# A change to a kernel

A Trainium2 kernel in Tile. Each change is traced through the code before it is run; then its result is given, and at the end why.

## The inputs

From the reference program:

~~~python
D_MODEL = 1024
BATCH = 1
SEQ = 2048
DEPTH = 1
D_INNER = D_MODEL
HEAD_DIM = 64
N_HEADS = D_INNER // HEAD_DIM
N_MIXERS = 2
GRID_W = 64
NA_ROWS = 8
NA_COLS = 16
NA_QBLOCK = 16
NA_KBLOCK = NA_QBLOCK + NA_COLS
DIL_PAIRS = ((128, 1), (512, 4), (2048, 16))
N_DIL_GROUPS = len(DIL_PAIRS)
RMS_EPS = 1e-6
NEG_INF = -1e30
kernel_name = "hybrid_natten_dilated_encoder"
_drawn_inputs = setup_inputs
def setup_inputs(seed: int = 0) -> dict:
    key = jax.random.key(seed)
    ks = jax.random.split(key, 10)
    f32 = jnp.float32
    n_in_a = 4 * D_INNER
    n_in_b = (3 * N_DIL_GROUPS + 1) * D_INNER
    return {
        "x": jax.random.normal(ks[0], (BATCH, SEQ, D_MODEL), f32),
        "norm_0": 1.0 + 0.02 * jax.random.normal(ks[1], (D_MODEL,), f32),
        "w_in_0": jax.random.normal(ks[2], (D_MODEL, n_in_a), f32) * D_MODEL ** -0.5,
        "rpb_0": 0.02 * jax.random.normal(ks[3], (N_HEADS, 2 * NA_ROWS - 1, 2 * NA_COLS - 1), f32),
        "w_out_0": jax.random.normal(ks[4], (D_INNER, D_MODEL), f32) * D_INNER ** -0.5,
        "norm_1": 1.0 + 0.02 * jax.random.normal(ks[5], (D_MODEL,), f32),
        "w_in_1": jax.random.normal(ks[6], (D_MODEL, n_in_b), f32) * D_MODEL ** -0.5,
        "w_out_1": jax.random.normal(ks[7], (D_INNER, D_MODEL), f32) * D_INNER ** -0.5,
        "norm_f": 1.0 + 0.02 * jax.random.normal(ks[8], (D_MODEL,), f32),
    }
def setup_inputs(seed=0):
    import zlib
    import numpy as np
    out = dict(_drawn_inputs(seed))
    spreads = {}
    factors = {'norm_0': 8.0, 'rpb_0': 24.106, 'norm_f': 8.985}
    for name, (base, spread) in spreads.items():
        noise = np.random.default_rng([zlib.crc32(name.encode()), seed]).standard_normal(out[name].shape)
        drawn = base * np.exp(spread * noise) if base else spread * noise
        out[name] = __import__('jax').numpy.asarray(drawn.astype(out[name].dtype))
    for name, factor in factors.items():
        out[name] = (out[name] * factor).astype(out[name].dtype)
    return out
~~~

## The kernel

This version passes the check below. Parts that the changes do not touch are left out, as marked.

~~~python
from contextlib import ExitStack
import numpy as np
import concourse.bass as bass
import concourse.tile as tile
from concourse import mybir
from concourse._compat import with_exitstack
from concourse.masks import make_identity
F32 = mybir.dt.float32
F32R = mybir.dt.float32r
BF16 = mybir.dt.bfloat16
I32 = mybir.dt.int32
AF = mybir.ActivationFunctionType
OP = mybir.AluOpType
PSUM = bass.MemoryType.PSUM
DRAM = bass.MemoryType.DRAM
S, D, H, HD = 2048, 1024, 16, 64
# ... lines 17 to 22 left out
RES_BUFS, RES_EARLY = 3, 1
# ... lines 24 to 27 left out
TAB_N = [(k1 - k0) * 24 for _, k0, k1 in TABLES]
# ... lines 29 to 48 left out
def build(ctx, tc, x, xr, xt, wg, tab, w_out, n0, nf, out):
# ... lines 50 to 57 left out
    wod = {f: dram.tile([128, 4, 2, 512], F32, name=f"wod{f}") for f in ("T1", "T2", "T3", "T4")}
# ... lines 59 to 61 left out
    one = ctx.enter_context(tc.tile_pool(name="one", bufs=1))
    xs = pool("xs", 32)
    wp = pool("wp", 8)
    raw = pool("raw", 6)
# ... lines 66 to 69 left out
    def vh(shape, dt, nm):
        if not vhalf:
            t = vp([128, 1024], dt, nm)
            vhalf.extend((t[:, :512], t[:, 512:]))
        return vhalf.pop(0)
# ... lines 75 to 79 left out
    ep = pool("ep", 2)
# ... lines 81 to 84 left out
    more = pool("more", 2)
    ev = pool("ev", 8)
    rbp = pool("rbp", 3)
# ... lines 88 to 91 left out
    z = ev([128, 512], BF16, "z")
    nc.vector.memset(z, 0.0)
    zp = bank(512, "zp")
    for _ in range(8):
        nc.tensor.matmul(zp, z[:, :128], z, start=True, stop=True)
    ident = one.tile([128, 128], F32, name="ident")
    make_identity(nc, ident)
# ... lines 99 to 101 left out
    rt = one.tile([128, 16], F32, name="rt")
    rth = one.tile([128, 8], F32, name="rth")
    g0 = one.tile([128, NK], F32, name="g0")
    accs = [one.tile([128, 512], F32, name=f"acc{i}") for i in range(2)]
    nc.scalar.dma_start(g0, n0)
    def rsqrt(y, m, n):
# ... lines 108 to 110 left out
        nc.vector.tensor_scalar(y.bitcast(I32), h, -1, 0x5F3759DF, op0=OP.mult, op1=OP.add)
        for _ in range(3):
            nc.gpsimd.tensor_tensor(a, y, y, OP.mult)
            nc.gpsimd.tensor_tensor(a, a, m, OP.mult)
            nc.gpsimd.tensor_scalar(a, a, -0.5, 1.5, op0=OP.mult, op1=OP.add)
            nc.gpsimd.tensor_tensor(y, y, a, OP.mult)
# ... lines 117 to 120 left out
    def load_item(it):
        kind, a, b = it
        t = raws[it] = raw([128, 512], F32, "raw")
# ... lines 124 to 128 left out
    def use_item(it):
        kind, a, b = it
        state["event"] = clock[0]
        t = raws.pop(it)
        if kind == "w":
# ... lines 134 to 137 left out
            split_to(wh[b][:, :, o:o + 256], wl[b][:, :, o:o + 256], t, None)
        else:
# ... lines 140 to 142 left out
            nc.vector.tensor_tensor(l, t, h.bitcast(F32), OP.subtract)
# ... lines 144 to 150 left out
    def stats(*cs):
        n = 4 * len(cs)
        m = tiny.tile([128, 8], F32, name="m")[:, :n]
        for i, c in enumerate(cs):
            ss = rows.pop(c)
            nc.vector.tensor_tensor(m[:, 4 * i:4 * i + 4], ss[:, 0:8:2], ss[:, 1:8:2], OP.add)
        nc.vector.tensor_scalar(m, m, 1.0 / D, EPS, op0=OP.mult, op1=OP.add)
        y = rt[:, 4 * cs[0]:4 * cs[0] + n]
        rsqrt(y, m, n)
        if cs[0] < 2:
            nc.gpsimd.tensor_scalar(rth[:, 4 * cs[0]:4 * cs[0] + n], y, 0.5, 1.0, op0=OP.mult, op1=OP.mult)
    dgs = {}
# ... lines 163 to 170 stand in the diff
    def spread_rstd(c):
        p = bank(512, "prb")
        h, l = dgs.pop(c)
        nc.tensor.matmul(p, onesr, h, start=True, stop=False)
        nc.tensor.matmul(p, onesr, l, start=False, stop=True)
        rb[c] = rbp([128, 512], F32, "rb")
        if c < 2:
            nc.scalar.activation(lay("k", rb[c]), of("k", p), AF.Copy)
        else:
            nc.scalar.activation(rb[c], p, AF.Copy)
    def reorder_rstd(c):
        t = rbp([128, 512], F32, "rb")
# ... lines 183 to 198 left out
    def load_ahead():
        while state["loaded"] < min(len(items), state["used"] + AHEAD):
            load_item(items[state["loaded"]])
            state["loaded"] += 1
    def consume(n, asked=False, turn=False):
        for _ in range(n):
# ... lines 205 to 214 left out
    def need(it):
        while it in items[state["used"]:]:
# ... lines 217 to 224 left out
    def store(key, lag, f):
        n = len(later)
        while n and later[n - 1][0] > clock[0] + lag:
            n -= 1
        later.insert(n, (clock[0] + lag, key, f))
    def due(n):
        clock[0] += n
        while later and later[0][0] <= clock[0]:
            later.pop(0)[2]()
    written = set()
    def must(*keys):
        assert all(k in written for k in keys), keys
        for n in range(len(later) - 1, -1, -1):
            if later[n][1] in keys:
                for _ in range(n + 1):
                    later.pop(0)[2]()
                break
    def evac(kind, hp, c, p, then):
        tmp = ev([128, 512], F32, "tmp")
        nc.vector.tensor_tensor(lay(kind, tmp), of(kind, p), lay(kind, rb[c]), OP.mult)
        then.append(lambda: give(kind, hp, c, tmp))
    def give(kind, hp, c, t, bank_=False):
        while sum(e[1][0] in "kqg" for e in later) > 1:
            later.pop(0)[2]()
        s = slice(c * 512, c * 512 + 512)
        written.add((kind, hp, c))
        to, at = (lambda o: lay(kind, o), of(kind, t)) if bank_ else (lambda o: o, t)
        if kind == "g":
            sg = ev([128, 512], F32, "sg")
            nc.scalar.activation(to(sg), at, AF.Tanh, scale=0.5)
            nc.vector.scalar_tensor_tensor(to(sg), to(sg), 1.0, at, op0=OP.add, op1=OP.mult)
            store(("g", hp, c), 12, lambda: nc.sync.dma_start(sgd[hp][:, s], sg))
            return
        if bank_:
            t = ev([128, 512], F32, kind)
            nc.scalar.activation(to(t), at, AF.Copy)
        store((kind, hp, c), 12, lambda: nc.sync.dma_start((qd if kind == "q" else kd)[hp][:, s], t))
    def evac_v(u, t, p):
        v = ev([128, 512], F32, "v")
        nc.scalar.activation(v, p, AF.Copy, scale=rth[:, t:t + 1] if t < 8 else 0.5)
        dst = vd[u].rearrange("h n d -> n h d")[t * 128:t * 128 + 128]
        written.add(("v", u, t))
        store(("v", u, t), 8, lambda: nc.sync.dma_start(dst, v.rearrange("p (h d) -> p h d", h=4)))
    order7 = (1, 6, 2, 7, 5, 4, 3)
# ... lines 269 to 281 stand in the diff
        def form(n, P):
            src = A[n, uses[P][0]]
            F[n, P] = t = wp([128, 2, 512], F32R, "f")
            split_to(t[:, 0], t[:, 1], src, HD ** -0.5 if us[n][0] == "q" else None)
        def sum_(n, f):
            a, b, o = {"S1": ("A21", "A22", OP.add), "S2": ("S1", "A11", OP.subtract),
                       "S3": ("A11", "A21", OP.subtract), "S4": ("A12", "S2", OP.subtract)}[f]
            A[n, f] = xp([128, 512], F32, "s") if f in ("S1", "S2") else A[n, {"S3": "A21", "S4": "A12"}[f]]
            nc.vector.tensor_tensor(A[n, f], A[n, a], A[n, b], o)
        def product(n, P):
# ... lines 292 to 295 left out
            x, t = X1[uses[P][1]], F.pop((n, P))
# ... lines 297 to 303 left out
        def keep(n):
            kind = us[n][0]
            U[n, 1] = ep([128, 512], F32, "p1")
            nc.scalar.activation(lay(kind, U[n, 1]), of(kind, B[n, 1]), AF.Copy)
        def add(n, i, P):
            kind = us[n][0]
            U[n, i] = xp([128, 512], F32, "u")
            nc.vector.tensor_tensor(lay(kind, U[n, i]), of(kind, B[n, P]), lay(kind, U[n, 1]), OP.add)
        def out_(n, a, c, P, u, then):
            kind, j = us[n]
            tmp = ev([128, 512], F32, "tmp")
            nc.vector.tensor_tensor(lay(kind, tmp), of(kind, B[n, P]), lay(kind, u), OP.add)
# ... lines 316 to 329 stand in the diff
            if f and n + 1 <= last:
                sum_(n + 1, f)
        def run():
            then = []
            for i, (n, P) in enumerate(seq):
                product(n, P)
                kind, j = us[n]
                now, then = then, []
                if P == 1:
                    keep(n)
                elif P == 6:
                    add(n, "2", 6)
                elif P == 2:
                    if c0 == 0:
                        evac(kind, 2 * j, c0, B[n, 2], then)
                    else:
                        then.append(lambda kind=kind, j=j, p=B[n, 2]: give(kind, 2 * j, c0, p, True))
                elif P == 7:
                    add(n, "3", 7)
                elif P == 5:
                    out_(n, 1, c0 + 1, 5, U[n, "3"], then)
                elif P == 4:
                    out_(n, 1, c0, 4, U[n, 1], then)
                elif P == 3:
                    out_(n, 0, c0 + 1, 3, U[n, "2"], then)
                for f in now:
                    f()
                ahead(i)
                also(n - last, i - 7 * n)
            for f in then:
                f()
        return ahead, run
# ... lines 362 to 364 left out
    def load_x(c0, f, k, to, cols=slice(0, 512)):
        r, c = int(f[1]) - 1, int(f[2]) - 1 + c0
        nc.sync.dma_start(to[:, cols], xt[(4 * r + k) * 128:(4 * r + k + 1) * 128, c * 512 + cols.start:c * 512 + cols.stop])
    def normed(f, c, k, t):
        nc.vector.scalar_tensor_tensor(t, t, gain(f, k), rb[c], op0=OP.mult, op1=OP.mult)
    def split_to(h, l, t, scale):
        if scale is None:
            nc.scalar.activation(h, t, AF.Copy)
            nc.vector.tensor_tensor(l, t, h.bitcast(F32), OP.subtract)
        else:
            nc.scalar.activation(h, t, AF.Copy, scale=scale)
            nc.vector.scalar_tensor_tensor(l, t, scale, h.bitcast(F32), op0=OP.mult, op1=OP.subtract)
    VR, W = {}, {}
    def load_v0(u, a, b, t=None, cols=slice(0, 512), by=nc.sync):
        key = u, a, b
        if key not in VR:
            VR[key] = t or raw([128, 512], F32, "raw")
        o = 512 * b
        by.dma_start(VR[key][:, cols], wg[KINDS["v"] + 2 * u + a, :, o + cols.start:o + cols.stop])
    def split_v(u, a, b, ks=(0, 1), by=None, fresh=True):
        t = VR[u, a, b].rearrange("p (k c) -> p k c", c=256)
        if ks[0] == 0 and (a == 0 if by is None else a == 1) and fresh:
# ... lines 387 to 389 left out
        if by is None:
            nc.scalar.activation(h, t[:, k], AF.Copy)
        else:
            by.tensor_copy(h, t[:, k])
        nc.vector.tensor_tensor(l, t[:, k], h.bitcast(F32), OP.subtract)
# ... lines 395 to 398 left out
    def values_of(X1, u, ts, ks):
        for t in ts:
            if ks[0] == 0:
                ps[t] = bank(512, "pv")
        for k in ks:
            x = X1["B%d%d" % (k // 4 + 1, ts[0] // 4 % 2 + 1)][k % 4]
            h, l = W[u, k // 2][0][:, k % 2], W[u, k // 2][1][:, k % 2]
            for m, (a, b) in enumerate(((x[0], h), (x[0], l), (x[1], h))):
                for t in ts:
# ... lines 408 to 417 left out
    def weights_ahead(k, i):
        b = RW.setdefault(k, {})
        if i == 0:
            t = mkp([128, 3, 512], F32, "raww")
            b.update(zip(("B11", "B12", "B21", "B22"), [t[:, j] for j in range(3)] + [lp([128, 512], F32, "raww")]))
# ... lines 423 to 425 left out
        if 3 <= i <= 6:
            to, x_, y_, o = (("B22", "B22", "B12", OP.subtract), ("B12", "B12", "B11", OP.subtract),
                             ("B11", "B11", "B22", OP.add), ("B21", "B21", "B11", OP.subtract))[i - 3]
            nc.vector.tensor_tensor(b[to], b[x_], b[y_], o)
        if 7 <= i <= 10:
            f, t = (("T2", b["B11"]), ("T3", b["B22"]), ("T1", b["B12"]), ("T4", b["B21"]))[i - 7]
            h, l = ev([128, 512], F32R, "wh"), t.bitcast(F32R)
            split_to(h, l, t, None)
            for m, v in enumerate((h, l)):
                written.add(("wo", k, f, m))
                store(("wo", k, f, m), 6, lambda m=m, v=v: nc.sync.dma_start(wod[f][:, k, m], v.bitcast(F32)))
    X2 = {}
    L2 = {}
    more_rows = {}
    def stage_one():
# ... lines 441 to 447 stand in the diff
              for f in ("B11", "B21", "B22")}
        spot = mkp([128, 3, 512], F32, "spot")
        land = {f: [p([128, 512], F32, "land") for _ in range(4)] for f, p in (("x22", xp), ("x11", vh))}
        land["x12"] = fours(kp, 2, F32)
        land["x12"] += fours(kp, 2, F32)
        sixth = sixths()
        land["x21"] = [spot[:, k] for k in range(3)] + [lp([128, 512], F32, "land")]
        row_at = [rbp([128, 512], F32, "row") for _ in range(3)]
        slots = places_of([(sp, 1)] * 2 + sixth + [(emp, 4)] * 2 + [(kp, 2)] * 2 + [(vh, 1)] * 2 + [(qp, 1)] * 2)
        def load(f, k):
            load_x(0, f, k, land[f][k])
        def split(f, t, k, scale=None):
            if f == "T4":
                X1.setdefault(f, []).append((xs([128, 512], F32R, "h"), xs([128, 512], F32R, "l")))
            elif f[0] == "T":
                X1.setdefault(f, []).append((next(slots), next(slots)))
            split_to(*X1[f][k], t, -1.0 if f == "T3" else scale and gain(scale, k))
        rows_in = {}
        def load_rows(*hs):
            for t, j in hs:
                rows_in[t, j] = row_at.pop(0)
                nc.sync.dma_start(rows_in[t, j], xr[t * 128:t * 128 + 128, 512 * j:512 * j + 512])
        def square_rows(*hs):
# ... lines 471 to 478 stand in the diff
            if m < 8 and i == 2:
                more_rows[m] = xp([128, 512], F32, "row"), xp([128, 512], F32, "row")
                for j in range(2):
                    nc.sync.dma_start(more_rows[m][j], xr[(8 + m) * 128:(9 + m) * 128, 512 * j:512 * j + 512])
            if m < 8 and i == 6:
                for j, t in enumerate(more_rows.pop(m)):
                    square(8 + m, j, t)
                if m in (3, 7):
                    stats(2 + m // 4)
            if (n, i) == (-3, 1):
                diagonal(2)
            if (n, i) == (-3, 3):
                spread_rstd(2)
            if (n, i) == (-3, 5):
                spot2 = mkp([128, 3, 512], F32, "spot")
                L2["x11"] = [spot2[:, k] for k in range(3)] + [lp([128, 512], F32, "land")]
                for k in range(4):
                    load_x(2, "x11", k, L2["x11"][k])
            if (n, i) == (-2, 2):
                L2["x21"] = [xp([128, 512], F32, "land") for _ in range(4)]
                for k in range(4):
                    load_x(2, "x21", k, L2["x21"][k])
# ... lines 501 to 503 left out
            if (n, i) == (-3, 4):
                diagonal(3)
            if n == 0:
                if i == 0:
                    for a, b in ((0, 0), (1, 0), (0, 1)):
                        load_v0(0, a, b)
                    X2["B11"] = [(xs([128, 512], F32R, "h"), xs([128, 512], F32R, "l")) for _ in range(4)]
                    for k in (0, 1):
                        split_to(*X2["B11"][k], L2["x11"][k], None)
                elif i == 1:
                    for a, b in ((1, 1), (0, 2), (1, 2)):
                        load_v0(0, a, b)
                    for k in (2, 3):
                        split_to(*X2["B11"][k], L2["x11"][k], None)
                    split_v(0, 0, 0)
                    split_v(0, 1, 0)
                elif i == 2:
                    X2["B21"] = [(xs([128, 512], F32R, "h"), xs([128, 512], F32R, "l")) for _ in range(4)]
                    split_v(0, 0, 1)
                elif i == 3:
                    split_v(0, 1, 1)
                    L2["x12"] = [vh([128, 512], F32, "land") for _ in range(4)]
                    for k in range(4):
                        load_x(2, "x12", k, L2["x12"][k])
                    for a in range(2):
                        load_v0(0, a, 3)
                elif i in (4, 5):
                    for k in (0, 1) if i == 4 else (2, 3):
                        split_to(*X2["B21"][k], L2["x21"][k], None)
                    if i == 5:
                        split_v(0, 0, 2)
# ... lines 535 to 541 stand in the diff
        nc.scalar.activation(onesr, ones, AF.Copy)
        load_v0(0, 1, 0, cols=parts_[0])
        load_x(0, "x11", 0, land["x11"][0], parts_[1])
        load_v0(0, 0, 0, cols=parts_[1])
        load_v0(0, 1, 0, cols=parts_[1])
        load("x11", 1)
        for b in (1, 2, 3):
# ... lines 549 to 555 left out
        for b in range(2):
            for a in range(2):
                load_v0(1, a, b)
                load_v0(1, a, b + 2)
                load("x12", 2 * b + a)
        for k in range(4):
            load("x22", k)
        halves_of = lambda c: [(4 * c + t, j) for t in range(4) for j in range(2)]
        U = {}
        blocks = {"A11": (0, 0), "A12": (0, 2), "A21": (1, 0), "A22": (1, 2)}
        places_v = {"S1": "A21", "S2": "A11", "S3": "A21", "S4": "A21"}
        WV_ = {}
# ... lines 568 to 570 left out
        def sum_v(f, *qs):
            x, y, o = {"S1": ("A21", "A22", OP.add), "S2": ("A21", "A11", OP.subtract),
                       "S3": ("A22", "A11", OP.subtract), "S4": ("A12", "A11", OP.subtract)}[f]
            for a, b in qs:
                nc.vector.tensor_tensor(raw_v(places_v[f], a, b), raw_v(x, a, b), raw_v(y, a, b), o)
        def form_v(f, b, as_=(0, 1)):
            if as_[0] == 0:
                WV_[f, b] = wp([128, 2, 512], F32R, "wh"), wp([128, 2, 512], F32R, "wl")
            for a in as_:
                t = raw_v(places_v.get(f, f), a, b).rearrange("p (k c) -> p k c", c=256)
                s = slice(a * 256, a * 256 + 256)
                split_to(WV_[f, b][0][:, :, s], WV_[f, b][1][:, :, s], t, None)
        bank_of = {1: 1, 2: 1, 3: 5, 6: 6, 7: 6, 4: 6, 5: 5}
        B = {}
        plan = []
        step = [0]
        def products_v(P, ts, ks):
            f = uses[P][0]
            for t in ts:
                if P == bank_of[P] and ks[0] == 0:
                    B[P, t] = bank(512, "pv")
                for k in ks:
                    x = X1[uses[P][1]][k]
                    h, l = (w[:, k % 2] for w in WV_[f, k // 2])
                    for m, (a, b) in enumerate(((x[0], h), (x[0], l), (x[1], h))):
                        while plan and plan[0][0] <= step[0]:
                            plan.pop(0)[1]()
                        nc.tensor.matmul(B[bank_of[P], t], a[:, t * 128:t * 128 + 128], b,
                                         start=P == bank_of[P] and k == 0 and m == 0, stop=k == 3 and m == 2,
                                         skip_group_check=True)
                        due(1)
                        step[0] += 1
        def send_v(u, t, v):
# ... lines 604 to 610 stand in the diff
            U[1, t] = xp([128, 512], F32, "u")
            nc.scalar.activation(U[1, t], B[1, t], AF.Copy)
        def add_v(to, P, t, x, made=None):
            U[to, t] = made or U[x, t]
            nc.vector.tensor_tensor(U[to, t], B[bank_of[P], t], U[x, t], OP.add)
        def t1(*ks):
            for k in ks:
                nc.vector.tensor_tensor(land["x12"][k], land["x12"][k], land["x11"][k], OP.subtract)
        def y1(*ks):
            for k in ks:
                T2[k] = ev([128, 512], F32, "y")
                nc.scalar.activation(T2[k], land["x12"][k], AF.Copy, scale=gain("x11", k))
        def less(to, x, *ks):
            for k in ks:
                t = land[x][k]
                nc.vector.scalar_tensor_tensor(T2[k] if to == "T2" else t, t, gain(x, k), T2[k], op0=OP.mult, op1=OP.subtract)
        T2 = {}
        spare = [ep([128, 512], F32, "u") for _ in range(2)] + [more([128, 512], F32, "u") for _ in range(2)]
        C11 = {}
        def cut(f, x, *ks):
            for k in ks:
                split(f, T2[k] if f == "T2" else land[x[:3]][k], k, x if f[0] == "B" else "x11" if f == "T1" else None)
        qs = [(a, b) for b in range(2) for a in range(2)]
        def at(n, f, *a):
            plan.append((n, lambda: f(*a)))
            plan.sort(key=lambda e: e[0])
        def copy_v(t):
            C11[t] = ev([128, 512], F32, "v")
# ... lines 639 to 702 stand in the diff
                for h in range(2):
                    for a in ((1, 0) if h == 0 else ()):
                        t = raw_v("A11", a, 0).rearrange("p (k c) -> p k c", c=256)
                        s = slice(a * 256, a * 256 + 256)
                        hi, lo = (w[:, :1, s] for w in WV_["A11", 0])
                        if a:
                            nc.vector.tensor_copy(hi, t[:, :1])
                        else:
                            split_to(*(t_[:, parts_[h]] for t_ in X1["B11"][0]), land["x11"][0][:, parts_[h]], gain("x11", 0))
                            nc.scalar.activation(hi, t[:, :1], AF.Copy)
                        nc.vector.tensor_tensor(lo, t[:, :1], hi.bitcast(F32), OP.subtract)
                    if h:
                        split_to(*(t_[:, parts_[h]] for t_ in X1["B11"][0]), land["x11"][0][:, parts_[h]], gain("x11", 0))
                    products_v(1, (2 * h, 2 * h + 1), (0,))
                continue
            for a in range(2):
                t = raw_v("A11", a, 0).rearrange("p (k c) -> p k c", c=256)
                s = slice(a * 256, a * 256 + 256)
                split_to(*(w[:, 1:, s] for w in WV_["A11", 0]), t[:, 1:], None)
            cut("B11", "x11", 1)
            products_v(1, range(4), (1,))
        products_v(1, range(4), (2, 3))
        products_v(2, range(4), (0, 1))
        products_v(2, range(4), (2, 3))
        for P in (5, 6, 7, 4, 3):
            products_v(P, range(4), (0,))
            products_v(P, range(4), (1,))
            products_v(P, range(4), (2, 3))
# ... lines 731 to 736 stand in the diff
        x22 = [xp([128, 512], F32, "land") for _ in range(4)]
        sixth = sixths()
        for k in range(4):
            load_x(2, "x22", k, x22[k])
        slots = {"T2": places_of([(emp, 4)] + [(kp, 2)] * 2),
                 "T3": places_of([(sp, 1)] * 2 + sixth),
                 "T4": places_of([(vh, 1)] * 4 + [(emp, 4)])}
        def also(n, i):
            if then:
                then.pop(0)()
            if -10 <= n < -2:
                weights_ahead(*divmod(7 * (n + 10) + i, 14))
            if (n, i) == (-1, 5):
                again = mkp([128, 3, 512], F32, "again")
                L2["x12"] = [again[:, k] for k in range(3)] + [lp([128, 512], F32, "again")]
                for k in range(4):
                    load_x(2, "x12", k, L2["x12"][k])
            if n == 0:
                if i == 0:
# ... lines 756 to 758 left out
                    for k in range(4):
                        normed("x12", 3, k, L2["x12"][k])
                if i in (1, 2, 3):
                    consume(1)
                if i == 4:
                    consume(1)
                    X2["B12"] = [(xs([128, 512], F32R, "h"), xs([128, 512], F32R, "l")) for _ in range(4)]
                if i in (4, 5):
                    for k in (0, 1) if i == 4 else (2, 3):
                        split_to(*X2["B12"][k], L2["x12"][k], None)
                if i in (5, 6):
                    consume(2)
        ahead, run = seven_products(units_two, 2, X2, also)
        def pair(u, ts, *do):
            for b in range(4):
                values_of(X2, u, ts, (2 * b, 2 * b + 1))
                if b < len(do):
                    do[b]()
        def both(*fs):
            return lambda: [f() for f in fs]
        def block(f, x, *ks):
            def g():
                if f not in X2:
                    X2[f] = [(xs([128, 512], F32R, "h"), xs([128, 512], F32R, "l")) for _ in range(4)]
                for k in ks:
                    normed(f, 3, k, x[k])
                    split_to(*X2[f][k], x[k], None)
# ... lines 786 to 790 left out
        def v(u, *ts):
            return lambda: [evac_v(u, t, ps[t]) for t in ts]
        def t123(*ks):
            def g():
                for k in ks:
                    a, b, c = x11[k], x12[k], x22[k]
                    e = nc.gpsimd if k == 3 else nc.vector
                    e.tensor_tensor(c, c, b, OP.subtract)
                    e.tensor_tensor(b, b, a, OP.subtract)
                    e.tensor_tensor(a, a, c, OP.add)
            return g
        def t4(*ks):
            def g():
                for k in ks:
                    nc.gpsimd.tensor_tensor(x21[k], x21[k], x11[k], OP.subtract)
            return g
        def form(f, x, *ks):
            def g():
                for k in ks:
                    h, l = next(slots[f]), next(slots[f])
                    X2.setdefault(f, []).append((h, l))
                    split_to(h, l, x[k], None)
            return g
        def t1(*ks):
            def g():
                for k in ks:
                    split_to(*X2["B12"][k], x12[k], None)
                X2["T1"] = X2["B12"]
            return g
# ... lines 820 to 829 stand in the diff
        for k in range(NK):
            for c in (2, 3):
                hh[k, c], hl[k, c] = X2["B%d%d" % (k // 4 + 1, c - 1)][k % 4]
    def values_left():
        for t in range(8, 16):
            c, o = t // 4, slice(t % 4 * 128, t % 4 * 128 + 128)
            p = bank(512, "pv")
# ... lines 837 to 840 left out
            for k in range(NK):
                if t >= 13 and ready["loaded"] < 2 and og_ready(ready["loaded"]):
# ... lines 843 to 848 left out
                for m, (x_, w_) in enumerate(((hh[k, c], h), (hh[k, c], l), (hl[k, c], h))):
# ... lines 850 to 920 left out
    def scores(i, between=None):
# ... lines 922 to 924 left out
        for C in cs:
# ... lines 926 to 929 left out
            for h, b in enumerate(FOURS[C % 2]):
# ... lines 931 to 937 left out
            got.append((C, pst))
        ST[i] = st = tiny.tile([128, 12], F32, name="st")
        for j, (C, pst) in enumerate(got):
# ... lines 941 to 951 left out
    def normalise(i):
        st = ST.pop(i)
        nc.vector.reciprocal(st[:, 8:12], st[:, 4:8])
        for j, C in enumerate(pairs[i][2]):
            for s in range(2):
# ... lines 957 to 959 left out
                else:
                    nc.gpsimd.tensor_scalar(X[i, C][s], X[i, C][s], st[:, o:o + 1], 1.0, op0=OP.mult, op1=OP.mult)
    def turns(m):
# ... lines 963 to 966 left out
        for j in range(3):
# ... lines 968 to 970 left out
            for s in range(2):
                for C in range(4):
                    for h in range(2):
# ... lines 974 to 976 left out
                        nc.tensor.transpose(to_, XF[2 * m + C // 2, C][s][q, j * k:j * k + k], ident[q, q])
# ... lines 978 to 981 left out
    def values(m):
# ... lines 983 to 985 left out
        vt = VT.pop((p, T))
        t = PT.pop(m).rearrange("p (s b q) -> p s b q", s=2, q=64)
        for C in range(4):
            X.pop((2 * m + C // 2, C))
            XF.pop((2 * m + C // 2, C))
# ... lines 991 to 997 left out
        og = ev([128, 512], F32, "og")
        nc.vector.tensor_tensor(og, o, SG.pop((p, T)), OP.mult)
# ... lines 1000 to 1003 left out
        def direct():
# ... lines 1005 to 1007 left out
            nc.vector.tensor_tensor(l, og[:, :256], h.bitcast(F32), OP.subtract)
# ... lines 1009 to 1012 left out
    def late_loads():
        for j in range(2):
            nc.sync.dma_start(accs[j], bass.AP(tensor=nf.tensor, offset=nf.offset + 512 * j,
                                               ap=[[0, 128], [1, 512]]))
            store(("nf", j), 40, lambda j=j: nc.scalar.activation(accs[j], accs[j], AF.Copy, scale=(0.5 * D) ** 0.5))
        late["nf"] = accs
    RES, G, Y = {}, {}, {}
    tiles = S // 256
# ... lines 1021 to 1028 left out
    def load_og(n):
        T, i = divmod(n, 4)
        must(*[("og", p, T) for p in range(NP) if slot(T, p) < parts(n)])
        if n == 1:
            G[n] = [ep([128, 4, 128], F32, "ograw") for _ in range(2)]
            for j, t in enumerate(G[n]):
# ... lines 1035 to 1040 left out
    def load_res(n, j):
        RES[n, j] = rbp([128, 512], F32, "xr")
        nc.sync.dma_start(RES[n, j], x[n * 128:n * 128 + 128, 512 * j:512 * j + 512])
    def split_og(n):
# ... lines 1045 to 1047 left out
        for j in range(2):
# ... lines 1049 to 1051 left out
            nc.vector.tensor_tensor(l[:, s], r, h[:, s].bitcast(F32), OP.subtract)
        G[n] = [(h[:, i], l[:, i]) for i in range(parts(n))]
        if parts(n) < NK:
            q = slice(n % 4 * 128, n % 4 * 128 + 128)
            G[n].append((LAST[n // 4][0][:, q], LAST[n // 4][1][:, q]))
    squared = [0]
    def add_rows(n, j, ps):
        xr = RES.pop((n, j))
# ... lines 1060 to 1062 left out
        y, st = (raw if j else ev)([128, 512], F32, "y"), Y[n][1]
        Y[n][0].append(y)
# ... lines 1065 to 1069 left out
    def finish(n):
# ... lines 1071 to 1076 left out
        def scale():
            for j in range(2):
                nc.vector.scalar_tensor_tensor(y[j], y[j], r, late["nf"][j], op0=OP.mult, op1=OP.mult)
# ... lines 1080 to 1086 left out
        else:
            roots.append((clock[0] + 8, n, root, scale, send))
    roots = []
    ended = [False]
    def run_roots():
        while roots and (roots[0][0] <= clock[0] or ended[0]):
            _, n, root, scale, send = roots.pop(0)
# ... lines 1094 to 1098 left out
    for k, (n, j) in enumerate(turns_):
        place.setdefault(n, k)
    ready = dict(loaded=0, split=0, res=RES_EARLY)
    late["loaded_at"] = {}
    def more_og():
        n = ready["loaded"]
        load_og(n)
        late["loaded_at"][n] = now()
        ready["loaded"] += 1
    def split_first(n):
        if ready["split"] == n < ready["loaded"] and whole(n):
            split_og(n)
            ready["split"] += 1
    split_run = [-1]
    def split_rows():
        n = ready["split"]
        if n < ready["loaded"] and "turn" in ready and place[n] <= ready["turn"] + (1 if split_run[0] == runs[0] else 3) and now() - late["loaded_at"][n] >= 40 and whole(n) \
                and sum(1 if len(g) == 2 else 2 for g in G.values()) <= 6:
            split_og(n)
            ready["split"] += 1
            split_run[0] = runs[0]
            return True
    def outputs():
        loaded_at = late["loaded_at"]
        def more_rows():
            load_res(*turns_[ready["res"]])
            ready["res"] += 1
        def ahead(k, i=0):
            n = ready["loaded"]
            if n < tiles and place[n] <= k + 4 and og_ready(n):
                more_og()
            if ready["res"] < min(squared[0] + RES_BUFS, k + 3, len(turns_)):
                more_rows()
            n = ready["split"]
            ready["turn"] = k
            if ended[0] and n < ready["loaded"] and place[n] <= k + 2 and now() - loaded_at[n] >= 28 and whole(n):
                split_og(n)
                ready["split"] += 1
        for k, (n, j) in enumerate(turns_):
            while n >= ready["loaded"]:
                ahead(k)
                if n >= ready["loaded"]:
                    yield None
            while n >= ready["split"]:
                while not whole(ready["split"]):
                    yield None
                split_og(ready["split"])
                ready["split"] += 1
            p = bank(512, "po")
            who = {slot(n // 4, q): q for q in range(NP)}
            for i in range(NK):
                gh, gl = G[n][i]
                q = who[i]
                while (q, j) not in woh:
# ... lines 1153 to 1161 left out
                ahead(k, i)
            while k >= ready["res"]:
# ... lines 1164 to 1169 left out
    def get4():
        return free4.pop(0) if free4 else wp([128, 1024], F32, "t4")
    def get2():
        if not free2 or grow and fed[0] >= 576:
            return grow.pop(0)([128, 512], F32, "t2")
        return free2.pop(0)
    WO = {}
    A, F, B, U, R, STF = {}, {}, {}, {}, {}, {}
# ... lines 1178 to 1183 left out
    def load_a(n, t=None):
# ... lines 1185 to 1188 left out
        A[n, "a"] = t.rearrange("p s c -> p (s c)")
        A[n, "A11"], A[n, "A12"] = (t[:, 4 * j:4 * j + 4].rearrange("p s c -> p (s c)") for j in range(2))
    def load_b(n, ts):
        T, i = 2 + n // 2, 2 * n % 4 + 1
        must(*[("og", p, T) for p in range(NP)])
        for j, t in enumerate(ts):
            A[n, "A2%d" % (j + 1)] = t
            nc.sync.dma_start(t.rearrange("p (s c) -> p s c", c=128), ogd[T][:, i, 4 * j:4 * j + 4])
    def row(n, a):
        return (8 + 2 * n + a) * 128
    def load_r(n, a, c):
        R[n, a, c] = t = get2()
        nc.sync.dma_start(t, x[row(n, a):row(n, a) + 128, 512 * c:512 * c + 512])
    def sum_a(n, f):
        a, b, o = {"S1": ("A21", "A22", OP.add), "S2": ("S1", "A11", OP.subtract),
                   "S3": ("A11", "A21", OP.subtract), "S4": ("A12", "S2", OP.subtract)}[f]
        A[n, f] = get2() if f in ("S1", "S2") else A[n, {"S3": "A21", "S4": "A12"}[f]]
        nc.vector.tensor_tensor(A[n, f], A[n, a], A[n, b], o)
    def form_a(n, P):
        F[n, P] = t = freer.pop(0) if freer else wp([128, 2, 512], F32R, "f")
        a = A[n, uses[P][0]]
        nc.scalar.activation(t[:, 0], a, AF.Copy)
        def low():
            nc.vector.tensor_tensor(t[:, 1], a, t[:, 0].bitcast(F32), OP.subtract)
            for v in {3: ("a",), 6: ("S2",), 5: ("S1",), 7: ("A21",), 4: ("A22",)}.get(P, ()):
# ... lines 1214 to 1216 left out
        if P in (1, 6, 5):
# ... lines 1218 to 1279 left out
    def evac_o(n, P):
# ... lines 1281 to 1296 left out
        elif P == 7:
# ... lines 1298 to 1301 left out
            waits.pop(n, lambda: None)()
# ... lines 1303 to 1346 left out
        def at(t, f, *a):
            store(("tail",), t, lambda: f(*a))
# ... lines 1349 to 1368 left out
        for n, P in order_t:
# ... lines 1370 to 1462 left out
def kernel(**inputs):
# ... lines 1464 to 1482 left out
    args = [nc.dram_tensor(f"in_{n}_dram", a.shape, mybir.dt.from_np(a.dtype), kind="ExternalInput").ap()
            for n, a in arrays.items()]
    args.append(nc.dram_tensor("out_0_dram", (S, D), F32, kind="ExternalOutput").ap())
# ... lines 1486 to 1490 left out
~~~

## The check

Each version is built for the chip and then run in the instruction-level simulator with its race detector on. The run must end, and the outputs must be finite and agree with the reference within bounds. A version can fail by a data race, a semaphore race, a deadlock, NaN or inf, wrong values, a read of memory that it has not written, or a refusal by the build. The simulator fills memory that was never written with NaN and refuses most reads of bytes that still belong to an earlier tile. Tile gives a tile its slot at its first write; tiles of one tag take their slots in the order in which the code first writes them, while other ready work may be reordered; a deadlock over slots is found when the kernel is built.

## Change 1, to the kernel above

~~~diff
--- before.py
+++ after.py
@@ -163,8 +163,8 @@
     def diagonal(c):
         dg = ev([128, 512], F32, "dg")
         for i in range(4):
-            nc.vector.tensor_scalar(dg[:, i * 128:(i + 1) * 128], ident, rt[:, 4 * c + i:4 * c + i + 1], None,
-                                    op0=OP.mult)
+            nc.gpsimd.tensor_scalar(dg[:, i * 128:(i + 1) * 128], ident, rt[:, 4 * c + i:4 * c + i + 1], 1.0,
+                                    op0=OP.mult, op1=OP.mult)
         dgs[c] = h, l = ev([128, 512], F32R, "dgh"), ev([128, 512], F32R, "dgl")
         nc.scalar.activation(h, dg, AF.Copy)
         nc.vector.tensor_tensor(l, dg, h.bitcast(F32), OP.subtract)
@@ -269,13 +269,13 @@
     uses = {1: ("A11", "B11"), 2: ("A12", "B21"), 3: ("S4", "B22"), 4: ("A22", "T4"),
             5: ("S1", "T1"), 6: ("S2", "T2"), 7: ("S3", "T3")}
     quarter = {"A11": 0, "A12": 1, "A21": 2, "A22": 3}
-    def seven_products(us, c0, X1, also):
+    def seven_products(us, c0, X1, also, lead=lambda i: 6, homes={}):
         seq = [(n, P) for n in range(len(us)) for P in order7]
         last = len(us) - 1
         A, F, B, U = {}, {}, {}, {}
         made = [0]
         def load_w(n, f):
-            A[n, f] = raw([128, 512], F32, "raw")
+            A[n, f] = homes.get((n, f)) or raw([128, 512], F32, "raw")
             k, j = us[n]
             b = 512 * quarter[f]
             nc.sync.dma_start(A[n, f], wg[KINDS[k] + j, :, b:b + 512])
@@ -316,14 +316,14 @@
             if c0 == 0:
                 nc.gpsimd.tensor_tensor(tmp, tmp, rb[c], OP.mult)
             then.append(lambda: give(kind, 2 * j + a, c, tmp))
-        def ahead(i, lead=6):
+        def ahead(i, more=0):
             n, j = divmod(i, 7)
             if j == 5 and n + 2 <= last:
                 for f in ("A21", "A22", "A11"):
                     load_w(n + 2, f)
             if j == 0 and n + 1 <= last:
                 load_w(n + 1, "A12")
-            while made[0] < len(seq) and made[0] <= i + lead:
+            while made[0] < len(seq) and made[0] <= i + lead(i) + more:
                 form(*seq[made[0]])
                 made[0] += 1
             f = {0: "S1", 1: "S2", 2: "S3", 4: "S4"}.get(j)
@@ -441,7 +441,7 @@
         us = [("k", j) for j in range(4)] + [(k, j) for j in range(4) for k in "qg"]
         for u, a, b in ((0, a, b) for b in range(4) for a in range(2)):
             VR[u, a, b] = xs([128, 512], F32, "raw")
-        for a, b in ((a, b) for b in range(3) for a in range(2)):
+        for a, b in ((a, b) for b in (2, 0, 1) for a in range(2)):
             VR[1, a, b] = raw([128, 512], F32, "raw")
         VR[1, 0, 3], VR[1, 1, 3] = accs
         X1 = {f: [(xs([128, 512], F32R, "h"), xs([128, 512], F32R, "l")) for _ in range(4)]
@@ -471,8 +471,11 @@
             for t, j in hs:
                 row_at.append(rows_in.pop((t, j)))
                 square(t, j, row_at[-1])
+        begun = []
         def also(n, i):
             m = n + len(us) - 1
+            if begun:
+                begun.pop(0)()
             if (m, i) == (4, 0):
                 reorder_rstd(0)
                 reorder_rstd(1)
@@ -535,7 +538,8 @@
                         split_v(0, 1, 2)
         norms = {(-2, 3): ("x11", 0), (-2, 5): ("x11", 1), (-1, 0): ("x11", 2), (-1, 1): ("x11", 3),
                  (-1, 3): ("x21", 0), (-1, 4): ("x21", 1), (-1, 5): ("x21", 2), (-1, 6): ("x21", 3)}
-        ahead, run = seven_products(us, 0, X1, also)
+        ahead, run = seven_products(us, 0, X1, also, lambda i: min(3 + max(i, 0) // 2, 6),
+                                    {(0, "A11"): accs[0], (0, "A12"): accs[1]})
         parts_ = slice(0, 256), slice(256, 512)
         load_v0(0, 0, 0, cols=parts_[0], by=nc.scalar)
         load_x(0, "x11", 0, land["x11"][0], parts_[0])
@@ -604,7 +608,10 @@
             dst = vd[u].rearrange("h n d -> n h d")[t * 128:t * 128 + 128]
             written.add(("v", u, t))
             store(("v", u, t), 8, lambda: nc.sync.dma_start(dst, v.rearrange("p (h d) -> p h d", h=4)))
-        def scaled(u, t, v):
+        def add_u3(t):
+            add_v(3, 7, t, 1, ev([128, 512], F32, "u3"))
+        def scaled(u, t, of_, i):
+            v = of_[i]
             nc.scalar.activation(v, v, AF.Copy, scale=rth[:, t:t + 1])
             send_v(u, t, v)
         def keep_v(t):
@@ -639,64 +646,72 @@
             nc.scalar.activation(C11[t], B[1, t], AF.Copy)
         def one_row(h):
             load_rows(h)
+        jobs = []
+        def job(ready, due_, ops, f, *a):
+            jobs.append((ready, due_, len(jobs), ops, f, a))
         at(12, form_v, "A11", 1)
         at(13, cut, "B11", "x11", 2, 3)
         for k in range(4):
-            at(14 + 6 * k, cut, "B21", "x21", k)
+            at(16 + 6 * k, cut, "B21", "x21", k)
         for b in range(2):
-            at(20 + 12 * b, form_v, "A12", b)
+            at(21 + 12 * b, form_v, "A12", b)
         for t in range(4):
             at(31 + 6 * t, keep_v, t)
             at(79 + 6 * t, copy_v, t)
-        for i, q in enumerate(qs):
-            at(46 + 4 * i, sum_v, "S1", q)
-            at(50 + 6 * i, t1, i)
-            at(66 + 8 * i, cut, "T1", "x12", i)
-            at(80 + 4 * i, sum_v, "S2", q)
-            at(60 + 8 * i, y1, i)
-            at(98 + 4 * i, less, "T2", "x22", i)
-            at(114 + 8 * i, cut, "T2", None, i)
-            at(150 + 4 * i, less, "T3", "x11", i)
-            at(140 + 4 * i, sum_v, "S3", q)
-            at(166 + 6 * i, cut, "T3", "x11_", i)
-            at(206 + 3 * i, sum_v, "S4", q)
-            at(184 + 4 * i, less, "T4", "x21", i)
-            at(200 + 6 * i, cut, "T4", "x21_", i)
-            at(258 + 5 * i, cut, "B22", "x22", i)
-        for b in range(2):
-            at(62 + 10 * b, form_v, "S1", b)
-            at(112 + 8 * b, form_v, "S2", b)
-            at(156 + 10 * b, form_v, "S3", b)
-            at(216 + 9 * b, form_v, "A22", b)
-            at(256 + 9 * b, form_v, "S4", b)
+        by = (0, 12, 24, 27)
+        for P, f, x, src, ready in ((5, "T1", t1, "x12", 46), (6, "T2", less, "x22", 84), (7, "T3", less, "x11", 130),
+                                    (4, "T4", less, "x21", 130)):
+            start = {5: 96, 6: 144, 7: 192, 4: 240}[P] - 12
+            for k in range(4):
+                d = start + by[k]
+                if f == "T1":
+                    job(ready, d - 5, 1, t1, k)
+                    job(ready, d, 1, cut, f, src, k)
+                    job(ready, d + 1, 0, y1, k)
+                else:
+                    job(ready, d - 5, 1, less, f, src, k)
+                    job(ready, d, 1, cut, f, src, k)
+        for P, f, start in ((5, "S1", 84), (6, "S2", 132), (7, "S3", 180), (4, "A22", 228), (3, "S4", 276)):
+            for b in range(2):
+                d = start + 24 * b
+                if f != "A22":
+                    job(46, d - 9, 1, sum_v, f, (0, b))
+                    job(46, d - 6, 1, sum_v, f, (1, b))
+                job(46, d, 2, form_v, f, b)
+        for k in range(4):
+            job(46, 276 + by[k], 1, cut, "B22", "x22", k)
         for t in range(4):
-            at(175 + 6 * t, lambda t=t: add_v(2, 6, t, 1, spare[t]))
-            at(223 + 6 * t, lambda t=t: add_v(3, 7, t, 1, ev([128, 512], F32, "u3")))
-            at(225 + 6 * t, lambda t=t: add_v(3, 5, t, 3))
-            at(271 + 6 * t, lambda t=t: add_v(1, 4, t, 1))
-            at(319 + 6 * t, lambda t=t: add_v(2, 3, t, 2))
-            at(266 + 4 * t, lambda t=t: scaled(0, t, C11[t]))
-            at(276 + 10 * t, lambda t=t: scaled(1, t, U[1, t]))
-            at(280 + 4 * t, lambda t=t: scaled(1, 4 + t, U[3, t]))
-            at(321 + 6 * t, lambda t=t: scaled(0, 4 + t, U[2, t]))
+            job(175 + 6 * t, 160 + 6 * t, 1, add_v, 2, 6, t, 1, spare[t])
+            job(223 + 6 * t, 200 + 6 * t, 1, add_u3, t)
+            job(225 + 6 * t, 280 + 3 * t, 1, add_v, 3, 5, t, 3)
+            job(271 + 6 * t, 310 + 8 * t, 1, add_v, 1, 4, t, 1)
+            job(266 + 4 * t, 266 + 4 * t, 0, scaled, 0, t, C11, t)
+            job(280 + 4 * t, 290 + 4 * t, 0, scaled, 1, 4 + t, U, (3, t))
         hs = halves_of(0) + halves_of(1)
         for i, h in enumerate(hs):
             at(100 + 8 * i, load_rows, h)
             at(122 + 8 * i, square_rows, h)
-        at(262, stats, 0, 1)
-        at(276, ahead, -9, -1)
-        at(280, ahead, -8, -1)
-        at(284, diagonal, 0)
-        at(290, ahead, -7, -1)
-        at(294, ahead, -6, -1)
-        at(298, diagonal, 1)
-        at(302, ahead, -5)
-        at(306, lambda: spread_rstd(0))
-        at(310, ahead, -4)
-        at(317, lambda: spread_rstd(1))
-        at(318, ahead, -3)
-        at(324, ahead, -2)
-        at(331, ahead, -1)
+        job(262, 262, 1, stats, 0, 1)
+        at(250, ahead, -9)
+        job(299, 303, 0.7, diagonal, 0)
+        job(312, 312, 0.7, diagonal, 1)
+        job(280, 284, 0, ahead, -8)
+        job(282, 304, 1, ahead, -7)
+        job(286, 308, 1, ahead, -6)
+        job(292, 322, 1, ahead, -5)
+        job(300, 326, 2, ahead, -3)
+        job(314, 328, 1, ahead, -2)
+        job(320, 334, 1, ahead, -1)
+        cursor = 60
+        while jobs:
+            ready = [e for e in jobs if e[0] <= cursor]
+            if not ready:
+                cursor = min(e[0] for e in jobs)
+                continue
+            e = min(ready, key=lambda e: e[1:3])
+            jobs.remove(e)
+            at(cursor, e[4], *e[5])
+            cursor += 2.8 * e[3]
         for k in range(2):
             if k == 0:
                 WV_["A11", 0] = wp([128, 2, 512], F32R, "wh"), wp([128, 2, 512], F32R, "wl")
@@ -731,6 +746,9 @@
         while plan:
             plan.pop(0)[1]()
         VR.clear()
+        begun.extend([lambda: [spread_rstd(0)] + [add_v(2, 3, t, 2) for t in (0, 1)],
+                      lambda: [spread_rstd(1)] + [add_v(2, 3, t, 2) for t in (2, 3)]]
+                     + [lambda t=t: scaled(*t) for t in [(1, t, U, (1, t)) for t in range(4)] + [(0, 4 + t, U, (2, t)) for t in range(4)]])
         run()
     def stage_two():
         x12, x11, x21 = L2["x12"], L2["x11"], L2["x21"]
@@ -820,10 +838,10 @@
         pair(0, (8, 9), both(w(0, 3), lambda: spread_rstd(3)), block("B12", x12, 0, 1), block("B12", x12, 2, 3),
              block("B22", x22, 0, 1))
         pair(0, (10, 11), both(v(0, 8, 9), block("B22", x22, 2, 3)), both(t123(0), t123(3)), t123(1), t123(2))
-        pair(0, (12, 13), v(0, 10, 11), form("T3", x22, 0, 1), both(form("T3", x22, 2, 3), lambda: ahead(-9, -1)),
+        pair(0, (12, 13), v(0, 10, 11), form("T3", x22, 0, 1), both(form("T3", x22, 2, 3), lambda: ahead(-9, -7)),
              form("T2", x11, 0, 1))
-        pair(0, (14, 15), both(v(0, 12, 13), form("T2", x11, 2, 3), lambda: ahead(-8, -1)), lambda: ahead(-7, -1),
-             both(lambda: ahead(-6, -1), lambda: ahead(-5), t1(0, 1)), both(lambda: ahead(-4), lambda: ahead(-3), lambda: ahead(-2)))
+        pair(0, (14, 15), both(v(0, 12, 13), form("T2", x11, 2, 3), lambda: ahead(-8, -7)), lambda: ahead(-7, -7),
+             both(lambda: ahead(-6, -7), lambda: ahead(-5), t1(0, 1)), both(lambda: ahead(-4), lambda: ahead(-3), lambda: ahead(-2)))
         ahead(-1)
         then = [both(v(0, 14, 15), t1(2, 3)), both(t4(0, 1, 2, 3), form("T4", x21, 0)), form("T4", x21, 1, 2), form("T4", x21, 3)]
         run()
~~~

### Trace

1. The diff, in order.
   - `diagonal`: DVE to GpSimd, `ident` times a column of `rt` into `dg` (ev).
   - `seven_products`: new `lead` and `homes`. `load_w` takes a home tile or a `raw` slot.
   - `ahead(i, more=0)`: the limit becomes `i + lead(i) + more`.
   - `VR[1, a, b]`: created in b order 2, 0, 1.
   - `also`: pops one `begun` entry per call.
   - Stage one call: lead `min(3 + max(i, 0) // 2, 6)`; A11 and A12 of unit 0 go to `accs[0]` and `accs[1]`.
   - `add_u3`, `scaled`: late lookup of the tile.
   - The fixed `at` steps become `job` entries, sorted by due step and placed by a cursor.
   - Stage one tail: `begun` receives `spread_rstd`, four `add_v(2, 3, t, 2)` and eight `scaled`.
   - Stage two: `ahead(-9..-6, -7)`.

2. `diagonal`. `dg`, `ident` and `rt` are SBUF tiles, so GpSimd may access them; the Trainium skill (PSUM) bars it only from PSUM. The second operation multiplies by 1.0, so the value is unchanged. `rt` comes from `stats`, a job at 262, before `diagonal` at ready 299. Closed.

3. `accs` has two owners. `VR[1, 0, 3], VR[1, 1, 3] = accs` are the b=1 half of block A22, since `"A22": (1, 2)`. Does `at(250, ahead, -9)`, which loads A11 of unit 0 into `accs[0]`, come before the last read by `form_v("A22", 1)`, due 252? The cursor starts at 60 and advances 2.8 per op. Jobs due before it, or tied and listed earlier: S1, S2 and S3 sums and forms 24; T1, T2 and T3 24; T4 six; `form_v("A22", 0)` two; `add_v(2, 6)` four; at most four of `add_u3`. That is 64 ops, so the cursor is near 60 + 179 = 239 at the latest, with no idle gap because S jobs are ready from 46. 239 is below 250, so the old contents are read first. `accs[1]` is loaded by `ahead(-7)`, ready only at 282. Closed.

4. PSUM banks shared between products. Each P takes 48 steps: P5 96–143, P6 144–191, P7 192–239, P4 240–287, P3 288–335. `add_u3(t)` must be emitted before P4's first matmul on t, at 240 + 3t. It is ready at 223 + 6t, so t = 3 gives 241 against 249; a two-op job can delay it by 5.6, to 246.6. P6 against P7: 193 against 201, similarly 198.6. `add_v(3, 5)` is due 280 + 3t against P3 at 288 + 3t. From a cursor near 241, the jobs ahead of it (rest of A22 and T4, stats, first S4 half, first B22 cut) are about ten ops, so it lands near 269 to 283. Closed.

5. Dependencies among jobs. S1 sum, form, S2 sum, form, S3 sum, form and S4 keep their order because the dues rise (75, 84, 123, 132, ...) and all are ready at 46. `add_v(3, 5)` is due by 289 and `scaled(1, 4 + t)` from 290. `scaled(0, t)` follows `stats` at 262. Closed.

6. `ahead` in stage one, by hand. For i < 0, `lead(i)` is 3, so forms are made while `made[0] <= i + 3`.
   - i = -9: divmod gives (-2, 5); loads A21, A22, A11 of unit 0. Limit -6, no form.
   - i = -8: (-2, 6). Limit -5, nothing.
   - i = -7: (-1, 0); loads A12, then sums S1 for unit 0. Limit -4, no form.
   - i = -6: (-1, 1); S2. Limit -3, no form.
   - i = -5: (-1, 2); S3. Limit -2, no form.
   - i = -3: (-1, 4); limit 0, forms `seq[0]` = (0, 1). Then `f = {0: "S1", 1: "S2", 2: "S3", 4: "S4"}.get(j)` gives S4, and `sum_(0, "S4")` runs.
   - i = -2: limit 1, forms `seq[1]` = (0, 6).
   - i = -1: limit 2, forms `seq[2]` = (0, 2).
   Every product has its form before `F.pop`, so no missing key arises.

7. What is (0, 2) formed from? `uses[2]` is `("A12", "B21")` and `form` reads `src = A[n, uses[P][0]]`, that is `A[0, "A12"]`, the tile `accs[1]`. But `A[n, f] = ... else A[n, {"S3": "A21", "S4": "A12"}[f]]` puts S4 in that same tile, and `nc.vector.tensor_tensor(A[n, f], A[n, a], A[n, b], o)` overwrites it with A12 − S2. That happened in `ahead(-3)`, before the form in `ahead(-1)`.

8. Can the job order put `ahead(-1)` first? `job(300, 326, 2, ahead, -3)` against `job(320, 334, 1, ahead, -1)`: the former has the earlier ready step and the earlier due, so it is always picked first, and `plan.sort` is stable. Tile keeps the write before the later read, so the read gets S4 deterministically. No race arises, only stale-by-name data.

9. The old code: the lead was 6, so `ahead(-4)` had limit 2 and formed (0, 2), and `ahead(-3)` then ran S4. The order was right there; the new lead of 3 reverses it. For unit 1, i = 4 has lead 5 and limit 9, which forms `seq[9]` = (1, 2) before its S4 sum. Later units with lead 6 also hold. Only unit 0 breaks.

10. The effect. Unit 0 is `("k", 0)`. Product 2 is now S4·B21 in place of A12·B21, and S4 = A12 − A21 − A22 + A11 is of full weight size. At P == 2, `evac(kind, 2 * j, c0, B[n, 2], then)` sends the result as keys of head pair 0 for tokens 0–511. These keys are finite but unrelated to the right ones, so the attention of those heads changes well past rounding.

11. The remaining hunks. `begun`: entry 0 runs in `also` after product 0 and entry 1 after product 1. `rb[0]` is first read by `evac` at i = 2 and `rb[1]` by `out_` at i = 4, both later. The four bank-5 tiles are freed by these two entries, while the bank-6 tiles are freed by `add_v(1, 4)`; nothing needs more banks before that. Two `raw` slots for A21 and A22 at 250 come from `VR[1, a, 2]`, whose last reader, `form_v("A22", 0)`, is emitted earlier. Stage two keeps lead 6: `ahead(-5)` limit 1, `ahead(-4)` limit 2 forms (0, 2), then `ahead(-3)` sums S4. Closed.

12. Weighing: no race, slot cycle or illegal operand emerged from the printed lines. The overwritten A12 of steps 6 to 8 occurs on every schedule and is properly synchronised, so the forecast is a run that ends with finite but wrong outputs.

Verdict before the run: it gives wrong values (chance of passing: 4 in 100).

### Result

The version deadlocked.

~~~text
DeadlockException: Deadlock detected!
Tile p1_985 (needed by I-986, InstActivation from kernel.py::307) is waiting for a slot of tag 'ep' of pool 'ep' (bufs=2); all of that tag's slots are held by u_265, u_266.
If the tiles on a line above must be live at the same time, raise bufs= for their tag or give some of them another tag.
  line 1504, in kernel: with tile.TileContext(nc) as tc:
~~~

## Trying a fix

`p1_985` is the first `keep(n)` activation; `u_265` and `u_266` are `spare[0]` and `spare[1]`, filling `ep`. Their last uses, `scaled(0, 4)` and `scaled(0, 5)` with the stores, became `begun` entries 6 and 7. `also` pops one entry per product after `keep`, so both activations stand behind the one that needs their slot, and `keep` of unit 1 precedes entry 7. The change set this off; formerly they ran at 321 and 327. Restore those positions and their `add_v(2, 3, ...)`. The four `scaled(1, t)` likewise hold `xp` slots past the row loads at `i == 2`, likely too few, so they become jobs after `add_v(1, 4, ...)`. Trace steps 6 to 9 also hold: `ahead(-3)` must form (0, 2) before S4.

~~~diff
--- before.py
+++ after.py
@@ -688,4 +688,8 @@
             job(266 + 4 * t, 266 + 4 * t, 0, scaled, 0, t, C11, t)
             job(280 + 4 * t, 290 + 4 * t, 0, scaled, 1, 4 + t, U, (3, t))
+            job(272 + 6 * t, 311 + 8 * t, 0, scaled, 1, t, U, (1, t))
+            if t < 2:
+                at(319 + 6 * t, add_v, 2, 3, t, 2)
+                at(321 + 6 * t, scaled, 0, 4 + t, U, (2, t))
         hs = halves_of(0) + halves_of(1)
         for i, h in enumerate(hs):
@@ -700,5 +704,5 @@
         job(286, 308, 1, ahead, -6)
         job(292, 322, 1, ahead, -5)
-        job(300, 326, 2, ahead, -3)
+        job(300, 326, 2, ahead, -3, 2)
         job(314, 328, 1, ahead, -2)
         job(320, 334, 1, ahead, -1)
@@ -747,7 +751,7 @@
             plan.pop(0)[1]()
         VR.clear()
-        begun.extend([lambda: [spread_rstd(0)] + [add_v(2, 3, t, 2) for t in (0, 1)],
+        begun.extend([lambda: spread_rstd(0),
                       lambda: [spread_rstd(1)] + [add_v(2, 3, t, 2) for t in (2, 3)]]
-                     + [lambda t=t: scaled(*t) for t in [(1, t, U, (1, t)) for t in range(4)] + [(0, 4 + t, U, (2, t)) for t in range(4)]])
+                     + [lambda t=t: scaled(0, 4 + t, U, (2, t)) for t in (2, 3)])
         run()
     def stage_two():
~~~

The two `ep` tiles now finish before the first `keep`, and their stores need no later activation. `ahead(-3, 2)` has limit 2, so (0, 1), (0, 6) and (0, 2) are formed before S4 overwrites A12; three `f` tiles beside four S4 tiles fit `wp`'s eight. The P3 matmuls on t = 0 and 1 end at steps 317 and 323, before their reads. The risk left is slot pressure in `xp`, `ev` or hidden lines that the first deadlock concealed. Chance of passing: 77 in 100.

The patched version passed the check.

The run confirms that the patched version builds and passes in the simulator; it was not run on a chip. It cures the slot shortage and the S4 fault for the check. It gives up part of the change: six of eight scalings and two `add_v(2, 3, ...)` return to the value steps. The four `scaled(1, t)` moves guess at the left-out size of `xp`; no run tested them alone.

## Why change 1 failed

The deciding rule is that a tile takes its slot at its first write, and a tag's slot comes free only after the holder's last use, its store included. `ep = pool("ep", 2)` gives two slots, and `run()` calls `keep(n)` before `also(...)`. Before the change, the two scalings stood inside the 336 value steps, ahead of the first `keep`.

The second fault follows from program order: Tile keeps a read after an earlier write of the same tile. A form emitted after `sum_(0, "S4")` therefore reads S4 under the name A12. The old lead of 6 had formed (0, 2) in `ahead(-4)`, before that sum.

On a chip. The build stops while the instructions are being ordered, so no program exists and nothing reaches a chip.

The trace in hindsight. Step 11 went wrong. It followed `begun` through `rb` and the PSUM banks, but never asked which slots `U[2, t]` keeps while it waits there. Step 12 then stated that no slot cycle emerged and forecast a run that ends; the build refused the version instead. Setting `spare` beside `ep = pool("ep", 2)` and `U[n, 1] = ep(...)` in `keep` would have shown two full slots and a third request.

The S4 fault of steps 6 to 9 stands in the code of the failing version, but that build stopped before any value was computed.

Step 3 missed one tied job: the T4 `cut` for k = 2 is also due at 252 and is listed earlier. The count is 65 ops, a cursor near 242, still below 250.

To carry over. When a change moves a tile's last uses later, list the first writes in the same pool tag that now stand ahead of those uses, and check that each finds a slot while the tile still holds its own.
